# GpSimd release of the `y_out` staging buffers at the end of each head pair

A Trainium2 kernel in raw Bass, reviewed for correctness before it was run.

## The reference

~~~python
import math
import jax, jax.numpy as jnp
from jax import lax
import numpy as np
D_MODEL = 1024
BATCH = 1
SEQ = 1024
DEPTH = 1
N_MEM = 256
HEAD_DIM = 64
N_DIL_HEADS = 8
N_FOX_HEADS = 8
DIL_WIDTH = N_DIL_HEADS * HEAD_DIM
FOX_WIDTH = N_FOX_HEADS * HEAD_DIM
MIX_WIDTH = DIL_WIDTH + FOX_WIDTH
IN_WIDTH = 3 * DIL_WIDTH + 3 * FOX_WIDTH + N_FOX_HEADS
DIL_CONFIGS = ((128, 1), (512, 4), (2048, 16))
BLOCK = 128
N_XATTN_HEADS = 4
XATTN_HEAD_DIM = D_MODEL // N_XATTN_HEADS
D_FF = 4 * D_MODEL
EPS = 1e-6
NEG = -1e30
kernel_name = "hybrid_dilated_fox_block"
def _rmsnorm(x, g):
    x32 = x.astype(jnp.float32)
    y = x32 * lax.rsqrt(jnp.mean(x32 * x32, axis=-1, keepdims=True) + EPS) * g.astype(jnp.float32)
    return y.astype(x.dtype)
def _alibi_slopes(n):
    return 2.0 ** (-(jnp.arange(1, n + 1, dtype=jnp.float32) * (8.0 / n)))
def _dilated_branch(q, k, v, slopes, window, dilation):
    B, S, H, Dh = q.shape
    span = dilation * BLOCK
    s_pad = -(-S // span) * span
    pad = ((0, 0), (0, s_pad - S), (0, 0), (0, 0))
    q, k, v = (jnp.pad(a, pad) for a in (q, k, v))
    L = s_pad // dilation
    nb = L // BLOCK
    def to_res(a):
        return a.reshape(B, L, dilation, H, Dh).transpose(0, 2, 1, 3, 4).reshape(B, dilation, nb, BLOCK, H, Dh)
    def with_prev(a):
        prev = jnp.pad(a, ((0, 0), (0, 0), (1, 0), (0, 0), (0, 0), (0, 0)))[:, :, :-1]
        return jnp.concatenate([prev, a], axis=3)
    qr = to_res(q)
    kb = with_prev(to_res(k))
    vb = with_prev(to_res(v))
    steps = window // dilation
    qi = jnp.arange(BLOCK)[:, None]
    kj = jnp.arange(2 * BLOCK)[None, :]
    delta = qi + BLOCK - kj
    blk = jnp.arange(nb)[:, None, None]
    valid = (delta >= 0) & (delta <= steps) & ((blk > 0) | (kj >= BLOCK))
    dist = (delta * dilation).astype(jnp.float32)
    bias = jnp.where(valid[:, None], -slopes[None, :, None, None] * dist[None, None], NEG)
    scale = 1.0 / math.sqrt(Dh)
    s = jnp.einsum('brnqhd,brnkhd->brnhqk', qr, kb).astype(jnp.float32) * scale + bias[None, None]
    lse = jax.nn.logsumexp(s, axis=-1)
    p = jnp.exp(s - lse[..., None])
    o = jnp.einsum('brnhqk,brnkhd->brnqhd', p, vb.astype(jnp.float32))
    o = o.reshape(B, dilation, L, H, Dh).transpose(0, 2, 1, 3, 4).reshape(B, s_pad, H, Dh)[:, :S]
    lse = lse.transpose(0, 1, 2, 4, 3).reshape(B, dilation, L, H).transpose(0, 2, 1, 3).reshape(B, s_pad, H)[:, :S]
    return o, lse
def _dilated_attention(q, k, v):
    slopes = _alibi_slopes(q.shape[2])
    outs, lses = [], []
    for window, dilation in DIL_CONFIGS:
        o, lse = _dilated_branch(q, k, v, slopes, window, dilation)
        outs.append(o)
        lses.append(lse)
    w = jax.nn.softmax(jnp.stack(lses, axis=0), axis=0)
    o = jnp.sum(w[..., None] * jnp.stack(outs, axis=0), axis=0)
    return o.astype(q.dtype)
def _forgetting_attention(q, k, v, log_f):
    B, S, H, Dh = q.shape
    nb = S // BLOCK
    c = jnp.cumsum(log_f, axis=1).transpose(0, 2, 1)
    qb = q.reshape(B, nb, BLOCK, H, Dh).transpose(1, 0, 2, 3, 4)
    cq = c.reshape(B, H, nb, BLOCK).transpose(2, 0, 1, 3)
    kpos = jnp.arange(S)
    scale = 1.0 / math.sqrt(Dh)
    def one_block(args):
        qblk, cblk, n = args
        s = jnp.einsum('bqhd,bkhd->bhqk', qblk, k).astype(jnp.float32) * scale
        s = s + (cblk[..., :, None] - c[:, :, None, :])
        qpos = n * BLOCK + jnp.arange(BLOCK)
        s = jnp.where((kpos[None, :] <= qpos[:, None])[None, None], s, NEG)
        p = jax.nn.softmax(s, axis=-1)
        return jnp.einsum('bhqk,bkhd->bqhd', p.astype(v.dtype), v)
    o = lax.map(one_block, (qb, cq, jnp.arange(nb)))
    return o.transpose(1, 0, 2, 3, 4).reshape(B, S, H, Dh)
def _hybrid_mixer(h, w_in, b_forget, w_out):
    B, S, _ = h.shape
    z = h @ w_in
    o0 = 3 * DIL_WIDTH
    o1 = o0 + 3 * FOX_WIDTH
    qa, ka, va = jnp.split(z[..., :o0], 3, axis=-1)
    qf, kf, vf = jnp.split(z[..., o0:o1], 3, axis=-1)
    gate = z[..., o1:]
    shp_a = (B, S, N_DIL_HEADS, HEAD_DIM)
    shp_f = (B, S, N_FOX_HEADS, HEAD_DIM)
    ya = _dilated_attention(qa.reshape(shp_a), ka.reshape(shp_a), va.reshape(shp_a))
    log_f = jax.nn.log_sigmoid(gate.astype(jnp.float32) + b_forget.astype(jnp.float32))
    yf = _forgetting_attention(qf.reshape(shp_f), kf.reshape(shp_f), vf.reshape(shp_f), log_f)
    y = jnp.concatenate([ya.reshape(B, S, DIL_WIDTH), yf.reshape(B, S, FOX_WIDTH).astype(ya.dtype)], axis=-1)
    return y @ w_out
def _cross_attention(h, m, w_xq, w_xk, w_xv, w_xo):
    B, S, _ = h.shape
    M = m.shape[1]
    q = (h @ w_xq).reshape(B, S, N_XATTN_HEADS, XATTN_HEAD_DIM)
    k = (m @ w_xk).reshape(B, M, N_XATTN_HEADS, XATTN_HEAD_DIM)
    v = (m @ w_xv).reshape(B, M, N_XATTN_HEADS, XATTN_HEAD_DIM)
    s = jnp.einsum('bqhd,bkhd->bhqk', q, k).astype(jnp.float32) / math.sqrt(XATTN_HEAD_DIM)
    p = jax.nn.softmax(s, axis=-1)
    o = jnp.einsum('bhqk,bkhd->bqhd', p.astype(v.dtype), v).reshape(B, S, N_XATTN_HEADS * XATTN_HEAD_DIM)
    return o @ w_xo
def _sq_relu_mlp(h, w_up, w_down):
    a = jax.nn.relu(h @ w_up)
    return (a * a) @ w_down
def setup_inputs(seed: int = 0) -> dict:
    key = jax.random.key(seed)
    ks = jax.random.split(key, 16)
    f32 = jnp.float32
    def w(k, shape):
        return jax.random.normal(k, shape, f32) * shape[0] ** -0.5
    def gain(k):
        return 1.0 + 0.05 * jax.random.normal(k, (D_MODEL,), f32)
    return {
        "x": jax.random.normal(ks[0], (BATCH, SEQ, D_MODEL), f32),
        "mem": jax.random.normal(ks[1], (BATCH, N_MEM, D_MODEL), f32),
        "g_mix": gain(ks[2]),
        "w_in": w(ks[3], (D_MODEL, IN_WIDTH)),
        "b_forget": 0.1 * jax.random.normal(ks[4], (N_FOX_HEADS,), f32),
        "w_out": w(ks[5], (MIX_WIDTH, D_MODEL)),
        "g_xattn": gain(ks[6]),
        "g_mem": gain(ks[7]),
        "w_xq": w(ks[8], (D_MODEL, N_XATTN_HEADS * XATTN_HEAD_DIM)),
        "w_xk": w(ks[9], (D_MODEL, N_XATTN_HEADS * XATTN_HEAD_DIM)),
        "w_xv": w(ks[10], (D_MODEL, N_XATTN_HEADS * XATTN_HEAD_DIM)),
        "w_xo": w(ks[11], (N_XATTN_HEADS * XATTN_HEAD_DIM, D_MODEL)),
        "g_mlp": gain(ks[12]),
        "w_up": w(ks[13], (D_MODEL, D_FF)),
        "w_down": w(ks[14], (D_FF, D_MODEL)),
        "g_final": gain(ks[15]),
    }
def reference(x, mem, g_mix, w_in, b_forget, w_out, g_xattn, g_mem, w_xq, w_xk, w_xv, w_xo,
              g_mlp, w_up, w_down, g_final):
    m = _rmsnorm(mem, g_mem)
    for _ in range(DEPTH):
        x = x + _hybrid_mixer(_rmsnorm(x, g_mix), w_in, b_forget, w_out)
        x = x + _cross_attention(_rmsnorm(x, g_xattn), m, w_xq, w_xk, w_xv, w_xo)
        x = x + _sq_relu_mlp(_rmsnorm(x, g_mlp), w_up, w_down)
    return _rmsnorm(x, g_final)
_drawn_inputs = setup_inputs
def setup_inputs(seed=0):
    import zlib
    import numpy as np
    out = dict(_drawn_inputs(seed))
    spreads = {}
    factors = {'b_forget': 2.707, 'g_xattn': 8.0, 'g_mem': 7.854, 'g_mlp': 6.335}
    for name, (base, spread) in spreads.items():
        noise = np.random.default_rng([zlib.crc32(name.encode()), seed]).standard_normal(out[name].shape)
        drawn = base * np.exp(spread * noise) if base else spread * noise
        out[name] = __import__('jax').numpy.asarray(drawn.astype(out[name].dtype))
    for name, factor in factors.items():
        out[name] = (out[name] * factor).astype(out[name].dtype)
    return out
~~~

## The kernel before

This version deadlocked:

~~~text
DeadlockException: Deadlock detected!
simulate(): machine quiescent with 33 timeline(s) still parked — deadlock:
  core 0 I-2028: parked on DeviceAcquire { device: Engine { engine: PE, component: WAIT_STAGE }, role: OTHER, parts: DeviceParts { mask: 65535, mode: 0 } }
  core 0 I-2028: parked on SemWait { wait: SyncWait { sync_type: semaphore, id: 150, ant_name: Some("pT_lo_done"), wait_mode: sem_ge_reg, wait_value: None, wait_reg: Some("PE_tmp_1983") }, receive_overhead_ns: 29 }
  core 0 I-2029: parked on DeviceAcquire { device: Engine { engine: PE, component: WAIT_STAGE }, role: OTHER, parts: DeviceParts { mask: 65535, mode: 0 } }
  core 0 I-2030: parked on DeviceAcquire { device: Engine { engine: PE, component: WAIT_STAGE }, role: OTHER, parts: DeviceParts { mask: 65535, mode: 0 } }
  core 0 I-2031: parked on DeviceAcquire { device: Engine { engine: PE, component: WAIT_STAGE }, role: OTHER, parts: DeviceParts { mask: 65535, mode: 0 } }
  core 0 I-2032: parked on DeviceAcquire { device: Engine { engine: PE, component: WAIT_STAGE }, role: OTHER, parts: DeviceParts { mask: 65535, mode: 0 } }
  core 0 I-2033: parked on DeviceAcquire { device: Engine { engine: PE, component: WAIT_STAGE }, role: OTHER, parts: DeviceParts { mask: 65535, mode: 0 } }
  core 0 I-2034: parked on DeviceAcquire { device: Engine { engine: PE, component: WAIT_STAGE }, role: OTHER, parts: DeviceParts { mask: 65535, mode: 0 } }
[cut]
~~~

Parts that the change does not touch are left out, as marked.

~~~python
import math
from contextlib import ExitStack
import numpy as np
import concourse.bass as bass
from concourse import mybir
P = 128
T = 1024
D = 1024
KT = D // P
TT = T // P
HALF = 512
N_MEM = 256
MT = N_MEM // P
HEAD = 64
PAIRS = 8
STEPS = 16
X_HEADS = 4
D_FF = 4096
GROUPS = D_FF // HALF
EPS = 1e-6
NEG = -1e30
DILATIONS = ((128, 1), (512, 4), (2048, 16))
GATE_COL = 6 * PAIRS // 2 * P
KB = 1024
V_, Q_, K_, GATE_ = range(4)
PAIR_TILES = ((V_, 0), (V_, 1), (Q_, 0), (K_, 0), (Q_, 1), (K_, 1))
FIRST_TILES = ((V_, 0), (Q_, 0), (K_, 0), (GATE_, 0), (GATE_, 1), (V_, 1), (Q_, 1), (K_, 1))
PRODUCTS = 3 * KT
Q_TILES = ((0, 0), (1, 0), (0, 3), (0, 1), (1, 3), (1, 1), (0, 2), (1, 2))
N_Q_TILES = len(Q_TILES)
STEP = tuple((h, 2 * i + odd) for h, i in Q_TILES for odd in range(2))
KEY_BLOCKS = tuple(qb + 1 for _, qb in STEP)
S_BLOCKS = 15
PT_BLOCKS = 22
PT_SIZE = tuple(4 * i + 3 for _, i in Q_TILES)
# ... lines 36 to 46 left out
def pair_steps(has_next):
# ... lines 48 to 52 left out
    for u in range(STEPS):
# ... lines 54 to 84 left out
        if u == STEPS - 1:
            order.append(("PV", N_Q_TILES - 1))
    return order
X_STEPS = [("S", 0), ("S", 1), ("N", 0), ("S", 2), ("N", 1), ("Q",), ("N", 2),
# ... lines 89 to 94 left out
Q_LAST = ((0, 0), (1, 0), (0, 1), (1, 1))
Y_STEPS = (4, 6, 8, 9, 11, 13, 14)
Y_PRODUCTS = 3 * (PAIRS - 1)
VT_STEPS = (6, 10)
def hybrid_layer(nc, x, mem, g_mix, w_in, b_forget, w_out, g_xattn, g_mem, w_xq, w_xk, w_xv, w_xo,
                 g_mlp, w_up, w_down, g_final, ident_c, masks_c, bias_c, out):
    f32, f32r = mybir.dt.float32, mybir.dt.float32r
    ALU, ACT, AX = mybir.AluOpType, mybir.ActivationFunctionType, mybir.AxisListType
# ... lines 103 to 109 left out
    bias_rows = nc.dram_tensor("bias_rows", (2 * PAIRS, 8, T), f32).ap()
    y_rows = nc.dram_tensor("y_rows", (PAIRS, P, T), f32).ap()
    inv_rows = nc.dram_tensor("inv_rows", (PAIRS, 2 * TT, P), f32).ap()
# ... lines 113 to 117 left out
    X = at("X", [P, TT, D], f32, 64)
# ... lines 119 to 141 left out
    V = [at(f"V{a}", [P, TT, 2, P], f32r, kb) for a, kb in enumerate((198, 114))]
# ... lines 143 to 146 left out
    S = at("S", [P, S_BLOCKS * P], f32, 86)
# ... lines 148 to 184 left out
    with ExitStack() as ctx:
        def sem(name):
            return ctx.enter_context(nc.semaphore(name))
        psS = [ctx.enter_context(nc.psum_tensor(f"psS{i}", [P, 1024], f32)) for i in range(2)]
        psG = [ctx.enter_context(nc.psum_tensor(f"psG{i}", [P, HALF], f32)) for i in range(2)]
        psO = ctx.enter_context(nc.psum_tensor("psO", [P, 2, HALF], f32))
# ... lines 191 to 252 left out
        sx_inv = sem("sx_inv")
        sx_norm = sem("sx_norm")
        sx_tr = sem("sx_tr")
        sx_pT = sem("sx_pT")
        hi_out = sem("hi_out")
        relu_out = sem("relu_out")
        sq_out = sem("sq_out")
        out_stored = [sem(f"out_stored{i}") for i in range(2)]
        PRO_TILES = len(FIRST_TILES)
        B_TILES = PRO_TILES + 7 * len(PAIR_TILES)
        def pt_places(part, u):
            first, n, even = pt_start(u // 2), KEY_BLOCKS[u], 1 - u % 2
            return part[:, first + even:first + even + 2 * n - 1:2, :]
        def S_of(u):
            n = KEY_BLOCKS[u % STEPS]
            first = 0 if u % 2 == 0 else S_BLOCKS - n
            return S[:, first * P:(first + n) * P]
        QK_COUNT = {j: n + 1 for n, j in enumerate(j for j, (chunk, _) in enumerate(PAIR_TILES) if chunk != V_)}
        LAST = len(PAIR_TILES) - 1
        SPLIT_AT = {("T", 1): 1, ("T", 6): 2, ("T", 14): 3}
        B_BLOCKS = 3 * PAIRS
        def body_tile(p, j):
            return p * len(PAIR_TILES) + (PRO_TILES + j + 1)
        def pair_slot(par, chunk):
            return (3 * (1 - par) + chunk) % 2
        OUT_SLOTS = (3, 4, 5, 6, 0, 1, 2, 7)
        XO_SLOTS = (3, 4, 2, 1, 0, 5, 6, 7)
        X_SLOTS = (3, 4)
        MLP_SLOTS = XO_SLOTS
        OUT_STEPS = (1, 4, 7, 10)
        def raw_of(m):
            if m < 8:
                i = (0, 0, 0, 0, 1, 0, 1, 0)[m]
                return i, (1, 2, 3, 4, 1, 5, 2, 6)[m]
            return m % 2, m // 2 + (3 if m % 2 == 0 else -1)
        N_M, N_C, N_X, N_F = TT, TT + MT, 2 * TT + MT, 3 * TT + MT
        C_OUT, C_XK, C_XV, C_XQ, C_XO, C_MLP = 0, 8, 16, 24, 32, 40
        G_OUT = B_TILES
        G_XK = G_OUT + 2 * TT
        G_XV = G_XK + KT
        G_XQ = G_XV + 2 * KT
        G_PV = G_XQ + 2 * KT
        G_XO = G_PV + 2 * KT
        G_MLP = G_XO + 2 * TT
        MLP_TILES = 8 + 2 * TT
        def sums_region():
            return psS[0][0:2 * TT, HALF:HALF + P]
        def v_region(region):
            return psS[region][:, HALF:2 * HALF].rearrange("p (b h d) -> p b h d", h=2, d=HEAD)
        def out_bank(t):
            if t in (2, 3, 4, 5):
                return psS[(t - 2) // 2][:, (t % 2) * HALF:(t % 2 + 1) * HALF]
            return psG[t % 2][:]
        block = ctx.enter_context(nc.Block())
        def pair_cols(w, p, j):
            c = (p // 4) * 3 * HALF + {V_: 2, Q_: 0, K_: 1}[j] * HALF + (p % 4) * P
            return w[:, :, c:c + P]
        @block.sync
        def _(sp):
            def gain(i, dst, g):
                sp.dma_start(dst[:], g.rearrange("(a d) -> a d", a=1).to_broadcast([P, D])).then_inc(gain_loaded[i], 16)
            def raw_pair(p, j, col=None):
                src = w_in_k[:, :, bass.ds(col, P)] if col is not None else pair_cols(w_in_k, p, j)
                if not isinstance(p, int) or 3 * p + j:
                    sp.wait_ge(lo_done, p * 3 + j)
                    sp.sem_inc(raw_gate, 1)
                sp.dma_start(raw[0][:].rearrange("p (k n) -> p k n", n=P), src).then_inc(rawB, 16)
            def bias(heads, par):
                for h, head in enumerate(heads):
                    for side, dst in ((0, qb_), (1, klb)):
                        rows4 = bias_rows[bass.ds(head, 1), 4 * side:4 * side + 4, :].rearrange("o r n -> (o r) n")
                        sp.dma_start(dst[par][h][HEAD:HEAD + 4, :].bitcast(f32), rows4).then_inc(bias_loaded[par], 16)
            def raw_block(m, i, src, shape):
                sp.wait_ge(lo_done, m + (B_BLOCKS - 1))
                sp.dma_start(shape(raw[i]), src).then_inc(rawC[i], 16)
            for t in range(TT):
                if t == 1:
                    gain(0, a_gain, g_mix)
                    sp.dma_start(ident[:], ident_c).then_inc(consts_loaded, 16)
                sp.dma_start(X[:, t, :], x_t[t]).then_inc(x_loaded[t], 16)
                if t == 3:
                    raw_pair(0, 0)
            for i in range(2):
                sp.dma_start(raw_first[i][:].rearrange("p (k n) -> p k n", n=P), pair_cols(w_in_k, 0, i + 1)).then_inc(raw_first_loaded[i], 16)
            sp.dma_start(b_col[:], b_forget.rearrange("(h a) -> h a", a=1)).then_inc(b_loaded, 16)
            sp.wait_ge(gate_zeroed, 1)
            sp.dma_start(gate_raw[:].rearrange("p (k n) -> p k n", n=P)[:, :, 0:8],
                         w_in_k[:, :, GATE_COL:GATE_COL + 8]).then_inc(gate_loaded, 16)
            sp.dma_start(bias_rows, bias_c).then_inc(bias_stored, 16)
            sp.dma_start(mask[:], masks_c[0]).then_inc(mask_loaded, 16)
            sp.wait_ge(bias_stored, 16)
            bias((0, 1), 0)
            for j in range(2):
                raw_pair(1, j)
            sp.wait_ge(gate_dve, 7)
            for r, src in ((4, cum_hi[:].bitcast(f32)), (5, cum_lo[:].bitcast(f32)), (2, gate_z[:]), (3, gate_e[:])):
                sp.dma_start(bias_rows[PAIRS:2 * PAIRS, r, :], src).then_inc(cum_stored, 16)
            sp.wait_ge(cum_stored, 64)
            def pair_loads(it, p, par):
                static = isinstance(p, int)
                k_col, next_col = (None, None) if static else (
                    sp.snap(((p + 1) // 4) * 1024 + (p + 1) * P + HALF), sp.snap(((p + 2) // 4) * 1024 + (p + 2) * P))
                heads = [2 * p + 2 + h if static else sp.snap(p * 2 + 2 + h) for h in range(2)]
                v_col = None if static else sp.snap(next_col + 2 * HALF)
                turn = None if static else sp.snap(it + 1)
                sp.wait_ge(qk_done, p * 16 + 1)
                bias(heads, 1 - par)
                raw_pair(p + 1, K_, k_col)
                if not static:
                    raw_pair(p + 2, V_, v_col)
                    raw_pair(p + 2, Q_, ((p + 2) // 4) * 1024 + (p + 2) * P)
                    if par == 1:
                        sp.wait_ge(max_done, p * 16 + 16)
                        sp.dma_start(mask[:], masks_c[bass.ds(turn, 1), :, :].rearrange("o p n -> (o p) n")).then_inc(mask_loaded, 16)
            with sp.Fori(0, 3) as it:
                for par in range(2):
                    pair_loads(it, it * 2 + par, par)
            pair_loads(3, 6, 0)
            def two_rows(w, half, i):
                return w[:, 2 * i:2 * i + 2, half * HALF:(half + 1) * HALF]
            def rows(r):
                return r[:].rearrange("p (k n) -> p k n", n=HALF)
            def cols(r):
                return r[:].rearrange("p (k n) -> p k n", n=P)
            def out_block(m):
                if m == 4:
                    sp.wait_ge(pv_done, PAIRS * N_Q_TILES)
                else:
                    before = max([n for n in range(m) if raw_of(n)[0] == raw_of(m)[0]], default=-1)
                    sp.wait_ge(lo_done, B_BLOCKS + before + 1)
                sp.dma_start(rows(raw[raw_of(m)[0]]), two_rows(w_out_k, m // 4, m % 4)).then_inc(rawC[raw_of(m)[0]], 16)
            def y_load(k):
                i = k % 4
                sp.wait_ge(y_stored, 16 * N_Q_TILES * (k + 1))
                sp.wait_ge(inv_stored, 16 * (k + 1))
                if k == 0:
                    sp.wait_ge(tile_done, body_tile(PAIRS - 1, -1))
                if k >= 4:
                    sp.wait_ge(y_scaled, k - 3)
                sp.dma_start(y_raw[k][:], y_rows[k]).then_inc(y_loaded[i], 16)
                for h in range(2):
                    inv = inv_rows[k, h * TT:(h + 1) * TT, :].rearrange("(a q) n -> a (q n)", a=1)
                    sp.dma_start(y_inv[i][h * HEAD:(h + 1) * HEAD, :], inv.to_broadcast([HEAD, T])).then_inc(y_loaded[i], 16)
            out_block(0)
            for k in range(PAIRS - 1):
                y_load(k)
                if k in (1, 3, 6):
                    out_block({1: 1, 3: 2, 6: 3}[k])
            out_block(5)
            out_block(4)
            y_load(PAIRS - 1)
            for t in range(TT):
                if t == 0:
                    sp.wait_ge(pv_done, PAIRS * N_Q_TILES)
                sp.dma_start(X[:, t, :], x_t[t]).then_inc(x_loaded[t], 16)
            gain(2, m_gain, g_mem)
            sp.dma_start(m_in[:], mem_t[0]).then_inc(m_loaded[0], 16)
            out_block(6)
            out_block(7)
            gain(1, c_gain, g_xattn)
            sp.wait_ge(n_hn, N_M + 1)
            sp.dma_start(m_in[:], mem_t[1]).then_inc(m_loaded[1], 16)
            for first, w in ((C_XK, w_xk_k), (C_XV, w_xv_k), (C_XQ, w_xq_k)):
                with sp.Fori(0, 4) as c:
                    for i in range(2):
                        raw_block(c * 2 + (first + i), i, w[:, :, bass.ds(c * 256 + i * P, P)], cols)
            for m in range(8):
                raw_block(C_XO + m, m % 2, two_rows(w_xo_k, m // 4, m % 4), rows)
                if m == 5:
                    sp.wait_ge(tile_done, G_XO)
                    gain(3, x_gain, g_mlp)
            with sp.Fori(0, GROUPS) as g:
                for i in range(8):
                    if i < 4:
                        raw_block(g * 8 + (C_MLP + i), i % 2, w_up_k[:, :, bass.ds(g * HALF + i * P, P)], cols)
                    else:
                        raw_block(g * 8 + (C_MLP + i), i % 2, w_down[bass.ds(g * HALF + (i - 4) * P, P), :], lambda r: r[:])
            sp.wait_ge(tile_done, G_MLP + (GROUPS - 1) * MLP_TILES + 8)
            gain(4, f_gain, g_final)
            for t in range(TT):
                sp.wait_ge(n_hn, N_F + t + 1)
                sp.dma_start(out_t[t], f_hn[t % 2][:]).then_inc(out_stored[t % 2], 16)
            for i in range(2):
                sp.wait_ge(out_stored[i], 16 * TT // 2)
        @block.gpsimd
        def _(pool):
            pool.sem_inc(y_free, 2)
            pool.sem_inc(inv_free, 1)
            def y_freed(p, u):
                pool.wait_ge(y_stored, p * (16 * N_Q_TILES) + 16 * (u + 1))
                pool.sem_inc(y_free, 1)
            def pair_pool(p, par, has_next):
                for ev in pair_steps(has_next):
                    kind, u = ev[0], ev[1]
                    if kind == "PV":
                        h, i = Q_TILES[u]
                        rows = y_rows[bass.ds(p, 1), h * HEAD:(h + 1) * HEAD, i * 2 * P:(i + 1) * 2 * P]
                        pool.wait_ge(o_out, p * N_Q_TILES + (u + 1))
                        pool.dma_start(rows.rearrange("o d n -> (o d) n"), y_out[u % 2][:]).then_inc(y_stored, 16)
                        if u == N_Q_TILES - 1:
                            y_freed(p, u)
                    elif kind == "T":
                        pool.wait_ge(pT_hi_done, p * 16 + (u + 1))
                        nc.gpsimd.tensor_tensor(pt_places(pT_lo, u), pt_places(pT_all, u), pt_places(pT_hi, u).bitcast(f32),
                                                ALU.subtract).then_inc(pT_lo_done, 1)
                        if u >= 4 and u % 2 == 0:
                            y_freed(p, u // 2 - 2)
                    elif kind == "RT":
                        rows = inv_rows[bass.ds(p, 1), :, :]
                        pool.wait_ge(inv_done, p + 1)
                        pool.dma_start(rows.rearrange("o q n -> (o q) n"), inv_T[par * 32:par * 32 + 2 * TT, :]).then_inc(inv_stored, 16)
                        y_freed(p, N_Q_TILES - 2)
                        pool.wait_ge(inv_stored, p * 16 + 16)
                        pool.sem_inc(inv_free, 1)
                    elif kind == "Y":
                        y_scale(u)
            def y_scale(k):
                pool.wait_ge(y_loaded[k % 4], 48 * (k // 4 + 1))
                nc.gpsimd.tensor_tensor(y_raw[k][:], y_raw[k][:], y_inv[k % 4][:], ALU.mult).then_inc(y_scaled, 1)
            with pool.Fori(0, 3) as it:
                for par in range(2):
                    pair_pool(it * 2 + par, par, True)
            pair_pool(6, 0, True)
            pair_pool(7, 1, False)
            y_scale(PAIRS - 1)
        @block.tensor
        def _(pe):
            def split_products(dst, parts, last_inc=None):
                n = len(parts)
                for k, (sh, sl, mh, ml) in enumerate(parts):
                    nc.tensor.matmul(dst, sh, mh, start=(k == 0), stop=False)
                    nc.tensor.matmul(dst, sh, ml, start=False, stop=False)
                    mm = nc.tensor.matmul(dst, sl, mh, start=False, stop=(k == n - 1))
                return mm
            def col_block(slot_hi, slot_lo, k):
                return slot_hi[:, k * P:(k + 1) * P], slot_lo[:, k * P:(k + 1) * P]
            def proj(j, chunk, half, r0, r1, slots):
                for r in range(r0, r1):
                    k, part = divmod(r, 3)
                    hi, lo = col_block(*slots[chunk], k)
                    mh = act_hi[:, k, half * HALF:(half + 1) * HALF]
                    ml = act_lo[:, k, half * HALF:(half + 1) * HALF]
                    a, b = ((hi, mh), (hi, ml), (lo, mh))[part]
                    mm = nc.tensor.matmul(psG[j % 2][:], a, b, start=(r == 0), stop=(r == 23))
                    if r == 23:
                        mm.then_inc(tile_done, 1)
            def scores(par, h, qb, u):
                n = (qb + 1) * P
                rows_q = slice(qb * P, (qb + 1) * P)
                for c in range(0, n, HALF):
                    dst = psS[u % 2][:, c:min(n, c + HALF)]
                    keys = slice(c, min(n, c + HALF))
                    nc.tensor.matmul(dst, qhl[par][h][:, rows_q], khh[par][h][:, keys], start=True, stop=False)
                    mm = nc.tensor.matmul(dst, qb_[par][h][:, rows_q], klb[par][h][:, keys], start=False, stop=True)
                mm.then_inc(qk_done, 1)
            def v_transposes(i, region):
                for b in range(4):
                    c = (4 * i + b) * P
                    mm = nc.tensor.transpose(psS[region][:, HALF + b * P:HALF + (b + 1) * P], vT[:, c:c + P], ident[:])
                mm.then_inc(vt_done, 1)
            def norm_tr(n, src):
                pe.wait_ge(n_hn, n + 1)
                if n >= 2:
                    pe.wait_ge(n_lo, n - 1)
                for k in range(KT):
                    mm = nc.tensor.transpose(psS[n % 2][:, k * P:(k + 1) * P], src[:, k * P:(k + 1) * P], ident[:])
                mm.then_inc(n_tr, 1)
            pe.wait_ge(consts_loaded, 16)
            for t in range(TT // 2):
                norm_tr(t, a_hn[t % 2])
            slots = [(w_hi[0], w_lo[0]), (w_hi[1], w_lo[1]), first_k, (gate_hi, gate_lo)]
            for j, (chunk, half) in enumerate(FIRST_TILES):
                if j == 0:
                    pe.wait_ge(n_lo, TT // 2)
                if j == 4:
                    pe.wait_ge(n_lo, TT)
                if j < 3:
                    pe.wait_ge(lo_done, j + 1)
                if j == 3:
                    pe.wait_ge(gate_lo_done, 1)
                if j >= 2:
                    pe.wait_ge(tile_out, j - 1)
                proj(j, chunk, half, 0, PRODUCTS, slots)
                if j < 2:
                    norm_tr(TT // 2 + 2 * j, a_hn[0])
                    norm_tr(TT // 2 + 2 * j + 1, a_hn[1])
            for i in range(2):
                v_transposes(i, i)
            pe.wait_ge(bias_loaded[0], 64)
            pe.wait_ge(tile_out, PRO_TILES - 1)
            scores(0, 0, 0, 0)
            def out_product(t, r):
                k, part = divmod(r, 3)
                tok, cs = slice(t * P, (t + 1) * P), slice((k % 2) * HALF, (k % 2 + 1) * HALF)
                hi, lo = w_hi[OUT_SLOTS[k // 2]][:, cs], w_lo[OUT_SLOTS[k // 2]][:, cs]
                a, b = ((act_hi, hi), (act_hi, lo), (act_lo, hi))[part]
                return nc.tensor.matmul(out_bank(t), a[:, k, tok], b, start=(r == 0), stop=(r == PRODUCTS - 1))
            def early_products(t, r0, r1):
                for r in range(r0, r1):
                    if t == 0 and r % 3 == 0:
                        pe.wait_ge(y_lo, r // 3 + 1)
                    if t == 0 and r % 6 == 0:
                        pe.wait_ge(lo_done, B_BLOCKS + C_OUT + r // 6 + 1)
                    if r == 0:
                        pe.wait_ge(tile_out, body_tile(PAIRS - 1, -1))
                    out_product(t, r)
            def pair_pe(p, par, has_next):
                for ev in pair_steps(has_next):
                    kind, u = ev[0], ev[1]
                    h, qb = STEP[u % STEPS]
                    if kind == "T":
                        pe.wait_ge(exp_done, p * 16 + (u + 1))
                        for b in range(qb + 1):
                            mm = nc.tensor.transpose(psS[u % 2][:, b * P:(b + 1) * P], S_of(u)[:, b * P:(b + 1) * P], ident[:])
                        mm.then_inc(tr_done, 1)
                    elif kind == "QK":
                        if u >= 2:
                            pe.wait_ge(pT_all_done, p * 16 + (u - 1))
                        if u == STEPS:
                            pe.wait_ge(tile_out, body_tile(p, 3))
                            pe.wait_ge(bias_loaded[1 - par], bias_count(p, par))
                            scores(1 - par, 0, 0, u)
                        else:
                            if u == 4:
                                pe.wait_ge(tile_out, body_tile(p, -1))
                            elif u == VT_STEPS[0] + 2 and has_next:
                                pe.wait_ge(vt_out, p * 2 + 3)
                            elif u == VT_STEPS[1] + 2 and has_next:
                                pe.wait_ge(vt_out, p * 2 + 4)
                            scores(par, h, qb, u)
                    elif kind == "RT":
                        pe.wait_ge(pT_all_done, p * 16 + 15)
                        nc.tensor.transpose(psS[0][:, HALF:HALF + P], row_sum[par][:], ident[:]).then_inc(sums_turned, 1)
                    elif kind == "P":
                        early_products(*ev[1:])
                    elif kind == "VT":
                        pe.wait_ge(tile_out, body_tile(p, u))
                        v_transposes(u, 0)
                    elif kind == "G":
                        j, r0, r1 = ev[1:]
                        chunk, half = PAIR_TILES[j]
                        if r0 == 0:
                            pe.wait_ge(tile_out, body_tile(p, j - 2))
                            if half == 0:
                                pe.wait_ge(lo_done, p * 3 + (3 + chunk + 1))
                        slot = pair_slot(par, chunk)
                        proj(j, 0, half, r0, r1, [(w_hi[slot], w_lo[slot])])
                    elif kind == "PV":
                        (h, i), first = Q_TILES[u], pt_start(u)
                        if u == 0:
                            pe.wait_ge(vt_out, p * 2 + 2)
                        pe.wait_ge(pT_lo_done, p * 16 + (2 * u + 2))
                        if u >= 2:
                            pe.wait_ge(o_out, p * N_Q_TILES + (u - 1))
                        for b in range(2 * i + 2):
                            n = 1 if b == 2 * i + 1 else 2
                            places = slice(first + 2 * b, first + 2 * b + n)
                            for part in (pT_hi, pT_lo):
                                mm = nc.tensor.matmul(psO[:, u % 2, 0:n * P], V[par][:, b, h, :],
                                                      part[:, places, :].rearrange("p b n -> p (b n)"),
                                                      start=(b == 0 and part is pT_hi), stop=(n == 1 and part is pT_lo))
                        mm.then_inc(pv_done, 1)
            def bias_count(p, par):
                if isinstance(p, int):
                    return 64 * ((p + 1) // 2 + 1)
                return (p + (2 + par)) * 32
            with pe.Fori(0, 3) as it:
                for par in range(2):
                    pair_pe(it * 2 + par, par, True)
            pair_pe(6, 0, True)
            pair_pe(7, 1, False)
            def token_tile(psum, t, slots4):
                parts = []
                for k in range(KT):
                    i = slots4[k // 2]
                    cs = slice((k % 2) * HALF, (k % 2 + 1) * HALF)
                    tok = slice(t * P, (t + 1) * P)
                    parts.append((act_hi[:, k, tok], act_lo[:, k, tok], w_hi[i][:, cs], w_lo[i][:, cs]))
                return split_products(psum[:], parts)
            def residual_product(g0, block0, w_slots, n0, hn, halves, before):
                for half in halves:
                    for t in range(TT):
                        g = g0 + half * TT + t
                        before(half, t)
                        if t == 0:
                            pe.wait_ge(lo_done, B_BLOCKS + block0 + 4 * half + 4)
                        pe.wait_ge(tile_out, g - 1)
                        token_tile(psG[g % 2], t, w_slots[4 * half:4 * half + 4]).then_inc(tile_done, 1)
                        if half and t >= 2:
                            norm_tr(n0 + t - 2, hn[(n0 + t) % 2])
            pe.wait_ge(inv_done, PAIRS)
            for t in (2, 3, 4, 5):
                early_products(t, 0, Y_PRODUCTS)
            pe.wait_ge(y_lo, PAIRS)
            for t in range(TT):
                if t >= 6:
                    pe.wait_ge(tile_out, G_OUT + t - 5)
                for r in range(Y_PRODUCTS if t < 6 else 0, PRODUCTS):
                    mm = out_product(t, r)
                mm.then_inc(tile_done, 1)
            def before_out(half, t):
                if t == 1:
                    for i in range(MT):
                        norm_tr(N_M + i, c_hn[i])
            def last_norm_trs(n0, hn):
                for t in (TT - 2, TT - 1):
                    norm_tr(n0 + t, hn[(n0 + t) % 2])
            residual_product(G_OUT, C_OUT, OUT_SLOTS, N_C, c_hn, (1,), before_out)
            def mem_chunk(g, slot):
                return split_products(psG[g % 2][:, 0:N_MEM],
                                      [(*col_block(w_hi[slot], w_lo[slot], k), mT_hi[:, k, :], mT_lo[:, k, :]) for k in range(KT)])
            pe.wait_ge(n_lo, N_M + MT)
# ... lines 665 to 771 left out
        def _(act):
# ... lines 773 to 847 left out
            def pair_act(p, par, has_next, splits):
                for ev in pair_steps(has_next):
# ... lines 850 to 864 left out
                    elif kind == "PV":
                        act.wait_ge(pv_done, p * N_Q_TILES + (u + 1))
                        if u:
                            act.wait_ge(o_out, p * N_Q_TILES + u)
                        nc.scalar.activation(o_low[:], psO[HEAD:P, u % 2, 0:2 * P], ACT.Copy).then_inc(o_low_out, 1)
                    elif kind == "last":
# ... lines 871 to 999 left out
        def _(dve):
# ... lines 1001 to 1116 left out
            def pair_dve(it, p, par, has_next, splits):
                for ev in pair_steps(has_next):
# ... lines 1119 to 1124 left out
                    elif kind == "PV":
                        dve.wait_ge(o_low_out, p * N_Q_TILES + (u + 1))
                        dve.wait_ge(y_free, p * N_Q_TILES + (u + 1))
                        for odd in range(2):
                            at_ = slice((1 - odd) * P, (2 - odd) * P)
# ... lines 1130 to 1321 left out
_INS = ["x", "mem", "g_mix", "w_in", "b_forget", "w_out", "g_xattn", "g_mem", "w_xq", "w_xk", "w_xv", "w_xo",
# ... lines 1323 to 1335 left out
def kernel(**inputs):
# ... lines 1337 to 1340 left out
    for name in _INS:
        a = np.ascontiguousarray(inputs[name])
        arrays[f"in_{name}_dram"] = a
        args.append(nc.dram_tensor(f"in_{name}_dram", a.shape, mybir.dt.from_np(a.dtype), kind="ExternalInput").ap())
    for name, a in _shape_constants().items():
        arrays[f"const_{name}_dram"] = a
        args.append(nc.dram_tensor(f"const_{name}_dram", a.shape, mybir.dt.from_np(a.dtype), kind="ExternalInput").ap())
    args.append(nc.dram_tensor("out_0_dram", (1, T, D), mybir.dt.float32, kind="ExternalOutput").ap())
# ... lines 1349 to 1352 left out
~~~

## The change

The GpSimd stream stores each query tile's output from the two `y_out` buffers to `y_rows`, then credits `y_free` so that the vector engine may refill a buffer. The change moves the credit for the seventh tile out of the "RT" step and into the last "PV" step, next to the credit for the eighth. The "RT" step then depends only on its own row-sum inverses and their store. The GpSimd stream can therefore reach the last two stores, and the next pair's `pT_lo` work, without waiting on a store it has not yet issued.

~~~diff
--- before.py
+++ after.py
@@ -449,8 +449,9 @@
                         rows = y_rows[bass.ds(p, 1), h * HEAD:(h + 1) * HEAD, i * 2 * P:(i + 1) * 2 * P]
                         pool.wait_ge(o_out, p * N_Q_TILES + (u + 1))
                         pool.dma_start(rows.rearrange("o d n -> (o d) n"), y_out[u % 2][:]).then_inc(y_stored, 16)
                         if u == N_Q_TILES - 1:
+                            y_freed(p, u - 1)
                             y_freed(p, u)
                     elif kind == "T":
                         pool.wait_ge(pT_hi_done, p * 16 + (u + 1))
                         nc.gpsimd.tensor_tensor(pt_places(pT_lo, u), pt_places(pT_all, u), pt_places(pT_hi, u).bitcast(f32),
@@ -460,9 +461,8 @@
                     elif kind == "RT":
                         rows = inv_rows[bass.ds(p, 1), :, :]
                         pool.wait_ge(inv_done, p + 1)
                         pool.dma_start(rows.rearrange("o q n -> (o q) n"), inv_T[par * 32:par * 32 + 2 * TT, :]).then_inc(inv_stored, 16)
-                        y_freed(p, N_Q_TILES - 2)
                         pool.wait_ge(inv_stored, p * 16 + 16)
                         pool.sem_inc(inv_free, 1)
                     elif kind == "Y":
                         y_scale(u)
~~~

## The check

The check is the build for the chip, then a run in the instruction-level simulator with its race detector on. The run must end, and the outputs must be finite and agree with the reference within bounds. The ways it can end:

A. it passes
B. a data race: two accesses to the same memory (SBUF, PSUM or DRAM) that nothing orders, a PSUM bank conflict among them
C. a semaphore race: a wait that different increments can meet, or an increment or clear that is not ordered with a wait and can change what the wait sees
D. deadlock or hang: instructions wait on each other for ever, whether the build finds the cycle, the simulator stops, or the run times out
E. NaN or inf turns up in an output or on the way
F. wrong values: finite, but they differ from the reference by more than the check allows
G. a read of memory that was never written or still holds another tile's data, or an access out of bounds
H. the build refuses the kernel: no space, an operand or instruction that the hardware rules do not allow, or a check of the builder such as low-precision accumulation
I. the chip stops the program with an error

## The review, before the run

**The old deadlock.** PE was parked on `pT_lo_done`, which only GpSimd raises. In "RT", GpSimd ran `y_freed(p, N_Q_TILES - 2)`, which waits for `y_stored >= 128p + 112`. That count needs the store of tile 6, which the same queue issues in its "PV" 6 step. The body of `pair_steps` is mostly hidden. The hang and the repair both fit an order T15, RT, PV6, PV7, in which GpSimd waits for its own later DMA. PE then stops at the next pair's PV 0. After the change RT waits only for `inv_done` and `inv_stored`, so this cycle is gone.

**Credits against waits.** `y_free` starts at 2. T4, T6, … T14 credit tiles 0 to 5, and PV7 now credits 6 and 7, which makes eight per pair. DVE waits for `p * N_Q_TILES + (u + 1)`.
- PV7 of a pair needs 8p+8, which is 2 plus 8p+6 credits. Those come from T14 at the latest, so PV7 does not depend on the moved credit.
- PV0 of the next pair needs 8p+9, which is the credit for tile 6.
- PV1 of the next pair needs the credit for tile 7.

The totals hold over the looped trips and the two static pairs, and no new cycle appears.

**inv path.** `inv_stored` has one DMA per pair. It is awaited at `p * 16 + 16` before `inv_free` is raised, so only one is in flight. Safe.

**SP's y_load.** `y_stored >= 128(k+1)` needs all eight stores of the pair. GpSimd waits for the same total before it issues any store of the next pair. Safe.

**Earlier tiles.** The credit for tile n sits in T(2n+4). Under the inferred order, PV n+1 comes after that step. GpSimd therefore drains store n before it issues store n+1, and each partial wait on `y_stored` has a single possible source.

**The doubtful place: PV7.** The step now runs in this order:
- wait for `o_out` 8p+8;
- `pool.dma_start(... y_out[u % 2][:]).then_inc(y_stored, 16)` for tile 7;
- `y_freed(p, u - 1)`, a wait for 128p+112;
- `y_freed(p, u)`, a wait for 128p+128.

With p = 0, T14 has established `y_stored = 96`. Store 6 (from `y_out[0]`) and store 7 (from `y_out[1]`) are both issued before the wait for 112. Either store's +16 takes the count from 96 to 112, and so does a mixture of their per-engine increments.

Nothing orders the two stores. The `o_out` wait shows only that DVE filled buffer 1, and DVE's PV7 needed credits no later than tile 5. The Trainium skill's page "DMA: Bandwidth & Descriptors" states that completion is not FIFO per issuing engine. It also says two in-flight DMAs sharing a semaphore can satisfy the earlier one's threshold early.

The credit issued on that wait lets DVE's PV0 of the next pair write `y_out[0]`, which store 6 may still be reading. The following wait for 128 is unambiguous, but it comes after the credit.

The rest of the kernel avoids this pattern. It uses `x_loaded[t]` per load, `rawC[i]` and `out_stored[i]` per buffer, and grouped DMAs awaited only at their full total. Placing `y_freed(p, u - 1)` before the tile 7 `dma_start` would keep the pattern.

**Other checks.** Shapes, dtypes, PSUM banks and arithmetic are untouched by the diff. PE's RT transpose into `psS[0][:, HALF:HALF + P]` is fenced by `pT_all_done` 15. Y events in the last pair wait on per-buffer `y_loaded` totals. On GpSimd, code after pair 0 was not reached by the deadlocked run, so some risk remains there.

**Least trust:** the wait for tile 6 after tile 7's store has been issued.

Chances: A 0.19, B 0.08, C 0.58, D 0.09, E 0.01, F 0.02, G 0.01, H 0.01, I 0.01.

Forecast: C

## The result

The version failed with a semaphore race.

~~~text
SemaphoreRace: Pool (I-817) waits for semaphore $157 y_stored >= 112, which can be met by Pool (I-805) (incremented it to 112) and also by Pool (I-813) (incremented it to 128): on hardware the wait may pass after either.
~~~

## The repair

A later version passed the same check. Against the failing version:

~~~diff
--- before.py
+++ after.py
@@ -441,22 +441,23 @@
             def y_freed(p, u):
                 pool.wait_ge(y_stored, p * (16 * N_Q_TILES) + 16 * (u + 1))
                 pool.sem_inc(y_free, 1)
             def pair_pool(p, par, has_next):
                 for ev in pair_steps(has_next):
                     kind, u = ev[0], ev[1]
                     if kind == "PV":
                         h, i = Q_TILES[u]
                         rows = y_rows[bass.ds(p, 1), h * HEAD:(h + 1) * HEAD, i * 2 * P:(i + 1) * 2 * P]
+                        if u == N_Q_TILES - 1:
+                            y_freed(p, u - 1)
                         pool.wait_ge(o_out, p * N_Q_TILES + (u + 1))
                         pool.dma_start(rows.rearrange("o d n -> (o d) n"), y_out[u % 2][:]).then_inc(y_stored, 16)
                         if u == N_Q_TILES - 1:
-                            y_freed(p, u - 1)
                             y_freed(p, u)
                     elif kind == "T":
                         pool.wait_ge(pT_hi_done, p * 16 + (u + 1))
                         nc.gpsimd.tensor_tensor(pt_places(pT_lo, u), pt_places(pT_all, u), pt_places(pT_hi, u).bitcast(f32),
                                                 ALU.subtract).then_inc(pT_lo_done, 1)
                         if u >= 4 and u % 2 == 0:
                             y_freed(p, u // 2 - 2)
                     elif kind == "RT":
                         rows = inv_rows[bass.ds(p, 1), :, :]
~~~

## Which parts matter

Each of these was run through the same check:

- only the part of the repair at lines 450 to 450 (from `pool.wait_ge(o_out, p * N_Q_TILES + (u + 1))`) of the failing version: passed the check
- only the part of the repair at lines 453 to 453 (from `y_freed(p, u - 1)`) of the failing version: deadlocked ("DeadlockException: Deadlock detected! / simulate(): machine quiescent with 31 timeline(s) still parked — deadlock: /   core 0 I-1474: parked on DeviceAcquire { device: Engine { engine: PE, component: WAIT_STAGE }, role: OTHER, parts: DeviceParts { mask: 65535, mode: 0 } }")

## Why

**The fault.** In the last "PV" step of a pair, the changed code stores tile 7 and only afterwards waits for tile 6:

- `pool.dma_start(rows.rearrange("o d n -> (o d) n"), y_out[u % 2][:]).then_inc(y_stored, 16)`
- `y_freed(p, u - 1)`, which waits on `y_stored` for `p * (16 * N_Q_TILES) + 16 * (u + 1)`, called with 6
- `y_freed(p, u)`, the same wait called with 7

**The arithmetic.** The tool's threshold of 112 is 16 * 7, so it belongs to p = 0 and tile 6. The credits in the "T" steps end with tile 5, so the largest count awaited before this point is 96.

The stores of tiles 6 and 7 can then be in flight together on one semaphore, and nothing orders their completions. The `o_out` wait between them speaks only of the filling of `y_out[1]`. The store of tile 6 takes the count to 112 and that of tile 7 takes it to 128. If tile 7 finishes first, its 16 alone reaches 112. The message names these two increments, I-805 to 112 and I-813 to 128. The wait for 128 needs both stores and is unambiguous.

**What the repair does.** It adds `y_freed(p, u - 1)` ahead of `pool.wait_ge(o_out, p * N_Q_TILES + (u + 1))`. Tile 7's store has not been issued there, so only tile 6 can bring 112. The queue issues store 6 in an earlier step, so GpSimd does not wait for a DMA of its own that comes later. This cures the race: the wait again proves that store 6 has landed. The insertion alone passed.

**The deleted line.** Removing the later `y_freed(p, u - 1)` keeps the books. With the insertion alone, tile 6 is credited twice, which makes nine credits per pair.

That version still passed, and the printed code shows why. PE's "PV" u waits for `pT_lo_done` at `p * 16 + (2 * u + 2)`, so DVE's "PV" u comes, through `pv_done`, `o_low_out` and that wait, after GpSimd's "T" 2u+1. For u of 2 or more, the earlier "T" 2u step has already waited for the store of tile u-2; for u of 0 and 1, the wait for all eight stores in the previous pair's last "PV" step comes before that pair of "T" steps. DVE's reuse of a buffer is therefore ordered even where `y_free` is too generous.

The deletion alone deadlocked, and the counts explain it. `y_free` then has seven credits per pair, so it stands at 9 after pair 0. The "T" steps of pair 1 bring it to 15. DVE's "PV" 7 of pair 1 waits for 16, while the next credit stands in GpSimd's "PV" 7 behind `o_out`, which waits for that same DVE step.

**Not settled.** Most of `pair_steps` is left out, so the exact cycle of the first deadlock is inferred. Whether later pairs would have been reported too is not shown, because the tool stopped at the first.

## On a chip

The wait itself is unsound on a chip: the Trainium skill's page "DMA: Bandwidth & Descriptors" says that two in-flight DMAs sharing a semaphore can fill the earlier one's threshold before it has landed. In the printed code the early credit seems to do no damage, because DVE's next write of `y_out[0]` also needs `pT_lo_done` from GpSimd's next pair, which stands behind the sound wait for 128. This rests on that page and the code; no run on a chip is shown.

## The review in hindsight

The forecast was right in letter, place and number. The deciding step was: "Store 6 (from `y_out[0]`) and store 7 (from `y_out[1]`) are both issued before the wait for 112." The review then saw that either +16 takes 96 to 112. It also named the repair that later passed, placing `y_freed(p, u - 1)` ahead of the tile 7 store.

There is one real flaw, in the consequence. The review says the credit "lets DVE's PV0 of the next pair write `y_out[0]`, which store 6 may still be reading." That treats `y_free` as the only gate on DVE.

DVE also waits for `o_low_out`, which follows `pv_done`. PE's "PV" 0 has `pe.wait_ge(pT_lo_done, p * 16 + (2 * u + 2))`, which for the next pair needs GpSimd's "T" 0 and "T" 1. Those come after `y_freed(p, u)` and its wait for 128. Following that chain would have separated an ambiguous wait from an overwritten buffer. It would also have put the chance of a data race on `y_out` lower.

## What to carry to other kernels

When a wait is moved to break a deadlock, check which increments of its semaphore are now issued before it. A partial threshold on a semaphore shared by several DMAs does not by itself prove a particular transfer once a later one may have been issued before the wait passes, unless the engine that issues the later one first waited for the counted ones. Consider waiting before the later one is issued, waiting for the full total, or using one semaphore per in-flight buffer, and then check the increments and the order of the waits again. Recount the credits as well: here one credit too few per pair deadlocked, while one too many passed because another chain of waits ordered the buffer.
